# Softmax reciprocals of the sparse attention kept at full width in the weight ring, with one transpose per head pair

A Trainium2 kernel in raw Bass, reviewed for correctness before it was run.

## The reference

~~~python
import math
import jax, jax.numpy as jnp
from jax import lax
import numpy as np
D_MODEL = 1024
BATCH = 1
SEQ = 1024
DEPTH = 2
MEM_LEN = 256
A_HEADS = 8
A_HEAD_DIM = 64
IDX_HEADS = 4
IDX_DIM = 64
TOPK_MAX = 256
B_HEADS = 4
B_QK_DIM = 64
B_V_DIM = 2 * B_QK_DIM
MIX_WIDTH = A_HEADS * A_HEAD_DIM + B_HEADS * B_V_DIM
MEM_HEADS = 4
MEM_HEAD_DIM = D_MODEL // MEM_HEADS
D_FF = 2816
CONV_WIDTH = 3
ROPE_THETA = 500000.0
ROPE_FRACTION = 4
Q_BLOCK = 128
EPS = 1e-6
SPLITS = (A_HEADS * A_HEAD_DIM, A_HEAD_DIM, A_HEAD_DIM,
          IDX_HEADS * IDX_DIM, IDX_DIM, IDX_HEADS,
          2 * B_HEADS * B_QK_DIM, 2 * B_HEADS * B_QK_DIM, B_HEADS * B_V_DIM)
IN_WIDTH = sum(SPLITS)
kernel_name = 'hybrid_dsa_diffattn_convglu_trunk'
def _rms_norm(x, g):
    xf = x.astype(jnp.float32)
    y = xf * lax.rsqrt(jnp.mean(xf * xf, axis=-1, keepdims=True) + EPS)
    return (y * g.astype(jnp.float32)).astype(x.dtype)
def _rope_tables(positions, rot_dim):
    inv_freq = ROPE_THETA ** (-jnp.arange(0, rot_dim, 2, dtype=jnp.float32) / rot_dim)
    ang = positions.astype(jnp.float32)[..., None] * inv_freq
    return jnp.cos(ang), jnp.sin(ang)
def _partial_rope(t, cos, sin):
    rot = t.shape[-1] // ROPE_FRACTION
    half = rot // 2
    tr = t[..., :rot].astype(jnp.float32)
    t1, t2 = tr[..., :half], tr[..., half:]
    c = cos[:, :, None, :]
    s = sin[:, :, None, :]
    rotated = jnp.concatenate([t1 * c - t2 * s, t2 * c + t1 * s], axis=-1).astype(t.dtype)
    return jnp.concatenate([rotated, t[..., rot:]], axis=-1)
def _to_blocks(t):
    b, s = t.shape[:2]
    return t.reshape((b, s // Q_BLOCK, Q_BLOCK) + t.shape[2:]).swapaxes(0, 1)
def _from_blocks(t):
    nb, b, qb = t.shape[:3]
    return t.swapaxes(0, 1).reshape((b, nb * qb) + t.shape[3:])
def _dsa_attention(q_a, k_a, v_a, q_idx, k_idx, w_idx):
    seq = q_a.shape[1]
    n_sel = min(TOPK_MAX, seq // 4)
    key_pos = jnp.arange(seq)
    q_pos = key_pos.reshape(seq // Q_BLOCK, Q_BLOCK)
    def block(args):
        qa_b, qi_b, wi_b, qp = args
        causal = key_pos[None, :] <= qp[:, None]
        dots = jnp.einsum('bqhd,bkd->bqhk', qi_b, k_idx,
                          preferred_element_type=jnp.float32) * IDX_DIM ** -0.5
        score = jnp.einsum('bqhk,bqh->bqk', jax.nn.relu(dots),
                           wi_b.astype(jnp.float32)) * IDX_HEADS ** -0.5
        score = jnp.where(causal[None], score, -jnp.inf)
        _, sel = lax.top_k(score, n_sel)
        k_sel = jax.vmap(lambda t, i: t[i])(k_a, sel)
        v_sel = jax.vmap(lambda t, i: t[i])(v_a, sel)
        valid = sel <= qp[None, :, None]
        logits = jnp.einsum('bqhd,bqkd->bqhk', qa_b, k_sel,
                            preferred_element_type=jnp.float32) * A_HEAD_DIM ** -0.5
        logits = jnp.where(valid[:, :, None, :], logits, -jnp.inf)
        p = jax.nn.softmax(logits, axis=-1)
        return jnp.einsum('bqhk,bqkd->bqhd', p.astype(v_sel.dtype), v_sel)
    out = lax.map(block, (_to_blocks(q_a), _to_blocks(q_idx), _to_blocks(w_idx), q_pos))
    return _from_blocks(out)
def _diff_attention(q_b, k_b, v_b, lam):
    seq = q_b.shape[1]
    key_pos = jnp.arange(seq)
    q_pos = key_pos.reshape(seq // Q_BLOCK, Q_BLOCK)
    def block(args):
        qb_blk, qp = args
        causal = key_pos[None, :] <= qp[:, None]
        logits = jnp.einsum('bqhcd,bkhcd->bhcqk', qb_blk, k_b,
                            preferred_element_type=jnp.float32) * B_QK_DIM ** -0.5
        logits = jnp.where(causal, logits, -jnp.inf)
        p = jax.nn.softmax(logits, axis=-1)
        a = p[:, :, 0] - lam * p[:, :, 1]
        return jnp.einsum('bhqk,bkhe->bqhe', a.astype(v_b.dtype), v_b)
    return _from_blocks(lax.map(block, (_to_blocks(q_b), q_pos)))
def _memory_attention(xn, memn, w_q, w_kv, w_o):
    b, s, _ = xn.shape
    m = memn.shape[1]
    q = (xn @ w_q).reshape(b, s, MEM_HEADS, MEM_HEAD_DIM)
    k, v = jnp.split(memn @ w_kv, 2, axis=-1)
    k = k.reshape(b, m, MEM_HEADS, MEM_HEAD_DIM)
    v = v.reshape(b, m, MEM_HEADS, MEM_HEAD_DIM)
    logits = jnp.einsum('bqhd,bkhd->bhqk', q, k,
                        preferred_element_type=jnp.float32) * MEM_HEAD_DIM ** -0.5
    p = jax.nn.softmax(logits, axis=-1)
    o = jnp.einsum('bhqk,bkhd->bqhd', p.astype(v.dtype), v).reshape(b, s, D_MODEL)
    return o @ w_o
def _conv_glu(xn, w_gate_up, conv_w, conv_b, w_down):
    g, u = jnp.split(xn @ w_gate_up, 2, axis=-1)
    g = lax.conv_general_dilated(
        g, conv_w[:, None, :].astype(g.dtype), window_strides=(1,),
        padding=[(CONV_WIDTH - 1, 0)], dimension_numbers=('NWC', 'WIO', 'NWC'),
        feature_group_count=D_FF) + conv_b
    return (jax.nn.silu(g) * u) @ w_down
def setup_inputs(seed: int = 0) -> dict:
    key = jax.random.key(seed)
    ks = jax.random.split(key, 24)
    f32 = jnp.float32
    def nrm(k, shape, scale):
        return jax.random.normal(k, shape, f32) * scale
    def gain(k, shape):
        return 1.0 + 0.02 * jax.random.normal(k, shape, f32)
    offset = jax.random.randint(ks[2], (BATCH, 1), 0, 1024, dtype=jnp.int32)
    positions = offset + jnp.arange(SEQ, dtype=jnp.int32)[None, :]
    return {
        'x': nrm(ks[0], (BATCH, SEQ, D_MODEL), 1.0),
        'mem': nrm(ks[1], (BATCH, MEM_LEN, D_MODEL), 1.0),
        'positions': positions,
        'mix_norm_g': gain(ks[3], (DEPTH, D_MODEL)),
        'w_in': nrm(ks[4], (DEPTH, D_MODEL, IN_WIDTH), D_MODEL ** -0.5),
        'lambda_q1': nrm(ks[5], (DEPTH, B_QK_DIM), 0.1),
        'lambda_k1': nrm(ks[6], (DEPTH, B_QK_DIM), 0.1),
        'lambda_q2': nrm(ks[7], (DEPTH, B_QK_DIM), 0.1),
        'lambda_k2': nrm(ks[8], (DEPTH, B_QK_DIM), 0.1),
        'diff_norm_g': gain(ks[9], (DEPTH, B_V_DIM)),
        'w_out': nrm(ks[10], (DEPTH, MIX_WIDTH, D_MODEL), MIX_WIDTH ** -0.5),
        'mem_attn_norm_g': gain(ks[11], (DEPTH, D_MODEL)),
        'mem_norm_g': gain(ks[12], (DEPTH, D_MODEL)),
        'w_q_mem': nrm(ks[13], (DEPTH, D_MODEL, D_MODEL), D_MODEL ** -0.5),
        'w_kv_mem': nrm(ks[14], (DEPTH, D_MODEL, 2 * D_MODEL), D_MODEL ** -0.5),
        'w_o_mem': nrm(ks[15], (DEPTH, D_MODEL, D_MODEL), D_MODEL ** -0.5),
        'ffn_norm_g': gain(ks[16], (DEPTH, D_MODEL)),
        'w_gate_up': nrm(ks[17], (DEPTH, D_MODEL, 2 * D_FF), D_MODEL ** -0.5),
        'conv_w': nrm(ks[18], (DEPTH, CONV_WIDTH, D_FF), CONV_WIDTH ** -0.5),
        'conv_b': nrm(ks[19], (DEPTH, D_FF), 0.02),
        'w_down': nrm(ks[20], (DEPTH, D_FF, D_MODEL), D_FF ** -0.5),
        'final_norm_g': gain(ks[21], (D_MODEL,)),
    }
def reference(x, mem, positions, mix_norm_g, w_in, lambda_q1, lambda_k1, lambda_q2,
              lambda_k2, diff_norm_g, w_out, mem_attn_norm_g, mem_norm_g, w_q_mem,
              w_kv_mem, w_o_mem, ffn_norm_g, w_gate_up, conv_w, conv_b, w_down,
              final_norm_g):
    b, s, _ = x.shape
    split_points = [int(v) for v in np.cumsum(SPLITS)[:-1]]
    cos, sin = _rope_tables(positions, A_HEAD_DIM // ROPE_FRACTION)
    h = x
    for l in range(DEPTH):
        xn = _rms_norm(h, mix_norm_g[l])
        proj = xn @ w_in[l]
        q_a, k_a, v_a, q_i, k_i, w_i, q_b, k_b, v_b = jnp.split(proj, split_points, axis=-1)
        q_a = _partial_rope(q_a.reshape(b, s, A_HEADS, A_HEAD_DIM), cos, sin)
        k_a = _partial_rope(k_a.reshape(b, s, 1, A_HEAD_DIM), cos, sin)[:, :, 0]
        q_i = _partial_rope(q_i.reshape(b, s, IDX_HEADS, IDX_DIM), cos, sin)
        k_i = _partial_rope(k_i.reshape(b, s, 1, IDX_DIM), cos, sin)[:, :, 0]
        q_b = _partial_rope(q_b.reshape(b, s, 2 * B_HEADS, B_QK_DIM), cos, sin)
        q_b = q_b.reshape(b, s, B_HEADS, 2, B_QK_DIM)
        k_b = _partial_rope(k_b.reshape(b, s, 2 * B_HEADS, B_QK_DIM), cos, sin)
        k_b = k_b.reshape(b, s, B_HEADS, 2, B_QK_DIM)
        v_b = v_b.reshape(b, s, B_HEADS, B_V_DIM)
        out_a = _dsa_attention(q_a, k_a, v_a, q_i, k_i, w_i)
        lam_init = 0.8 - 0.6 * math.exp(-0.3 * l)
        lam = (jnp.exp(jnp.sum(lambda_q1[l].astype(jnp.float32) * lambda_k1[l].astype(jnp.float32)))
               - jnp.exp(jnp.sum(lambda_q2[l].astype(jnp.float32) * lambda_k2[l].astype(jnp.float32)))
               + lam_init)
        out_b = _diff_attention(q_b, k_b, v_b, lam)
        out_b = _rms_norm(out_b, diff_norm_g[l]) * (1.0 - lam_init)
        mixed = jnp.concatenate([out_a.reshape(b, s, -1), out_b.reshape(b, s, -1)], axis=-1)
        h = h + mixed @ w_out[l]
        h = h + _memory_attention(_rms_norm(h, mem_attn_norm_g[l]), _rms_norm(mem, mem_norm_g[l]),
                                  w_q_mem[l], w_kv_mem[l], w_o_mem[l])
        h = h + _conv_glu(_rms_norm(h, ffn_norm_g[l]), w_gate_up[l], conv_w[l], conv_b[l], w_down[l])
    return _rms_norm(h, final_norm_g)
_drawn_inputs = setup_inputs
def setup_inputs(seed=0):
    import zlib
    import numpy as np
    out = dict(_drawn_inputs(seed))
    spreads = {}
    factors = {'diff_norm_g': 3.555,
     'mem_attn_norm_g': 8.0,
     'mem_norm_g': 8.0,
     'ffn_norm_g': 3.036,
     'conv_b': 4.238,
     'final_norm_g': 2.742}
    for name, (base, spread) in spreads.items():
        noise = np.random.default_rng([zlib.crc32(name.encode()), seed]).standard_normal(out[name].shape)
        drawn = base * np.exp(spread * noise) if base else spread * noise
        out[name] = __import__('jax').numpy.asarray(drawn.astype(out[name].dtype))
    for name, factor in factors.items():
        out[name] = (out[name] * factor).astype(out[name].dtype)
    return out
~~~

## The kernel before

This version passed the check below.

Parts that the change does not touch are left out, as marked.

~~~python
from contextlib import ExitStack
import math
import numpy as np
import concourse.bass as bass
from concourse import mybir
DEPTH, T, D, MEM, F = 2, 1024, 1024, 256, 2816
P = 128
KC = D // P
NB = T // P
HALF = 512
A_HEADS, DH, I_HEADS, B_HEADS = 8, 64, 4, 4
TOPK = 256
EPS = 1e-6
NEG = -1.0e30
DN = 8
FG = [22 - 2 * DN]
NF = F // P
SEL = [qb for qb in range(NB) if (qb + 1) * P > TOPK]
SO = [P * qb * (qb + 1) // 2 for qb in range(NB)]
SC_W = P * NB * (NB + 1) // 2
HALF_ROT, REST = 8, 48
W_RA, W_RB, W_IQ, W_VA, W_KA = 14 * HALF_ROT, 16 * HALF_ROT, 5 * REST, DH + I_HEADS + REST, DH + I_HEADS
R_RA1, R_RA2, R_IQ = 0, W_RA, 2 * W_RA
R_VA = R_IQ + W_IQ
R_KB = R_VA + W_VA
R_RB1 = R_KB + 8 * REST
R_RB2 = R_RB1 + W_RB
R_QB = R_RB2 + W_RB
R_QA = R_QB + 8 * REST
C_VB = R_QA + 8 * REST
IN_W = C_VB + B_HEADS * P
G_MIX, G_MQ, G_MK, G_FF, G_DIFF = 0, 8, 16, 24, 32
G_CB, G_CW, G_LAM = 33, 33 + NF, 33 + 4 * NF
G_W = G_LAM + 4 * DH
# ... lines 35 to 46 left out
UNITS = weight_units()
U = len(UNITS)
U_AT = {(k, i): n for n, (k, i, _, _) in enumerate(UNITS)}
F0 = [2 * DN]
OM, DOWN = U_AT["om", 0], U_AT["down", (0, 0)]
PRODUCTS = [("B22", "a"), ("B11", "b"), ("X3", "a"), ("X4", "b"), ("X1", "c"), ("X6", "a"), ("X7", "b")]
NPR = len(PRODUCTS)
NQ = NPR * (NF - 1)
ND = NPR * DN
NW = NQ + ND
DN_SUMS = 2 * DN
DN_PRODUCTS = [("B22",), ("B11",), ("B12", "B22", -1), ("B21", "B11", -1), ("B11", "B12", 0), ("B21", "B22", 0), ("B11", "B22", 1)]
DN_ADDS = [[(0, 0, -1), (1, 1, 1)], [(0, 0, 1), (1, 1, -1)], [(0, 1, 1)], [(1, 0, 1)], [(1, 1, -1)], [(0, 0, -1)], [(0, 0, 1), (1, 1, -1)]]
DN_FIRST = (0, 1, NPR - 1)
SUMS = [0, 1, 4, 5, 6]
BLOCKS_AT = {m: [("X6", m)] for m in range(4)}
BLOCKS_AT.update({m: [("X4", m - 4), ("X3", m - 4)] for m in range(4, 7)})
BLOCKS_THEN = [[("X4", 3), ("X3", 3)], [("X1", k) for k in range(4)], [("X7", k) for k in range(4)]]
BLOCKS = sum((BLOCKS_AT[m] for m in range(7)), []) + sum(BLOCKS_THEN, [])
NBL = len(BLOCKS)
N_EARLY = sum(len(BLOCKS_AT[m]) for m in range(7))
# ... lines 68 to 72 left out
RAW_FIRST = [b for b in BLOCKS if b[0] in ("X1", "X3", "X4")]
SUM_FIRST = [b for b in BLOCKS if b[0][0] == "X"]
CHUNK_AT = [4, 5, 0, 1, 2, 3]
CHUNK_STEP = {4 * DN: [0, 1], 5 * DN + 6: [2, 3], 6 * DN + 4: [4, 5]}
# ... lines 77 to 81 left out
N_PROJ = U_AT["qa", 2] + 1
FIRST_ROW = {"ra": R_RA1, "iq": R_IQ, "va": R_VA, "kb": R_KB, "rb": R_RB1, "qb": R_QB, "qa": R_QA}
TILES = [n for n in range(N_PROJ) if UNITS[n][0] != "vb"]
TILE_ROW = {}
for _n in TILES:
    TILE_ROW[_n] = FIRST_ROW[UNITS[_n][0]] + sum(UNITS[_m][3] for _m in TILES if _m < _n and UNITS[_m][0] == UNITS[_n][0])
FROM_PSUM = ("qb", "qa")
# ... lines 89 to 92 left out
TILES_OF = {m: [r for r, n in enumerate(TILES) if section(n) == m] for m in range(N_PROJ + 1)}
VW_AFTER = U_AT["kb", 0]
MEM_AFTER = U_AT["iq", 1]
I_BLOCKS = {U_AT["kb", 0]: [7, 6], U_AT["kb", 1]: [5, 4], U_AT["kb", 2]: [3, 2]}
I_LAST = U_AT["kb", 2]
ROUNDS = {n: 2 for n in range(I_LAST + 2, N_PROJ)}
# ... lines 99 to 101 left out
STEPS = [(h, NB - 1 - i if h % 2 else i) for h in range(B_HEADS) for i in range(NB)]
STEP_AT = {step: u for u, step in enumerate(STEPS)}
POOL_SPLITS = range(U_AT["qb", 0], N_PROJ + 1)
B_STEPS = [u for u, (_, qb) in enumerate(STEPS) if qb < NB // 2][:32 - sum(ROUNDS.values())]
B_LATE = 3
KV_JOBS = 4 * KC
KV_B = {2: [0, 1], 3: [2, 3], 12: [4], 13: [5], 14: [6], 15: [7], 16: [8], 17: [9], 18: [10], 19: [11], 28: [12], 29: [13], 30: [14], 31: [15]}
KV_A = {1: [16, 17, 18], 2: [19, 20, 21], 8: [22, 23], 10: [24, 25], 12: [26, 27], 16: [28, 29, 30, 31]}
assert sorted(sum(KV_B.values(), []) + sum(KV_A.values(), [])) == list(range(KV_JOBS))
KV_SLOT = (N_PROJ + 1) % 2
# ... lines 112 to 153 left out
OUT_ORDER = [5, 6, 7, 4, 0, 1, 2, 3]
MEMORY = [("qm", 0), ("ssqc", 1), ("qm", 1), ("qm", 2), ("SM", 0), ("qm", 3), ("qm", 4), ("SM", 1), ("qm", 5), ("qm", 6), ("qm", 7)]
# ... lines 156 to 179 left out
JOBS = [(0, "X", tb) for tb in range(NB)] + [(l, *job) for l in range(DEPTH) for job in layer_jobs(l)]
JOBS += [(DEPTH - 1, "Y", 0), (DEPTH - 1, "ssqc", 3)] + [(DEPTH - 1, "Y", tb) for tb in range(1, NB)]
J = {name: n for n, name in enumerate(JOBS)}
assert len(J) == len(JOBS)
SETS = 4
FIRST_SEL = (B_HEADS - 1) * NB + 4
assert FIRST_SEL > B_STEPS[-1] + 1
BY_VEC, BY_ACT = SEL[:3], SEL[3:]
TAB_STEPS = 12
REFUSED = 16384.0
NORMS = 3
def program(nc, x, mem, pos, cols, gfin, w_in, w_out, w_q, w_kv, w_o, w_gu, w_dn, ident_in, vecs_in, cmask_in, h_spill, qk_spill, v_spill, cs_spill, act_spill, xm_spill, kv_spill, rows_sum, cols_sum, out):
    f32, f32r, i32, i16, u16, u8, i8 = (mybir.dt.float32, mybir.dt.float32r, mybir.dt.int32, mybir.dt.int16, mybir.dt.uint16, mybir.dt.uint8, mybir.dt.int8)
    ALU, ACT, AX = mybir.AluOpType, mybir.ActivationFunctionType, mybir.AxisListType
    ctx = ExitStack()
    with ctx:
# ... lines 196 to 198 left out
        KB = 1024
        XH, XL, RING, TAB, HB, AB = 0, 32 * KB, 64 * KB, 88 * KB, 96 * KB, 128 * KB
        AB_W = 18496
        CONST = AB + AB_W * 4
# ... lines 203 to 208 left out
        tok_out = at("tok_out", [P, NB, D], f32, XL)
        raw = [at(f"raw{s}", [P, KC * P], f32, RING + 4 * KB * s) for s in range(2)]
        w_hi = [at(f"w_hi{s}", [P, KC * P], f32r, RING + 8 * KB + 4 * KB * s) for s in range(2)]
        w_lo = [at(f"w_lo{s}", [P, KC * P], f32r, RING + 16 * KB + 4 * KB * s) for s in range(2)]
        cos_t = at("cos_t", [P, T], f32, TAB)
        sin_t = at("sin_t", [P, T], f32, TAB + 4 * KB)
        h_t = at("h_t", [P, KC, T], f32, HB)
        mixed = at("mixed", [P, KC, T], f32, HB)
        q_idx = at("q_idx", [P, 4, T], f32r, HB)
        k_idx = at("k_idx", [P, 2, T], f32r, HB + 16 * KB)
        relu_b = at("relu_b", [P, 2, T], f32, HB + 24 * KB)
        stack_at = [HB, XL]
        q_b = [at(f"q_b{s}", [P, 2, T], f32r, stack_at[s]) for s in range(2)]
        k_b = [at(f"k_b{s}", [P, 2, 2, T], f32r, stack_at[s] + 8 * KB) for s in range(2)]
        v_pair = at("v_pair", [P, 2, T], f32, HB + 24 * KB)
        v_b = [v_pair[:, s, :] for s in range(2)]
        out_b = at("out_b", [P, B_HEADS, NB, P], f32, XH)
        pt_b = at("pt_b", [P, NB, HALF], f32, XH + 16 * KB)
        xmore = at("xmore", [P, 2, T], f32, XL + 24 * KB)
        off = [0]
        def ab(name, shape, dt=f32, start=None):
# ... lines 230 to 236 left out
        score = ab("score", [P, SC_W], start=0)
        va = ab("va", [P, NB, DH])
        wi = ab("wi", [P, NB, I_HEADS])
        xb_at = off[0]
# ... lines 241 to 255 left out
        k_low_rest = ab("k_low_rest", [P, sc_w - lw], u16, start=AB_W - (sc_w - lw) // 2)
        k_low_first = at("k_low_first", [P, lw], u16, TAB + 1152)
        kv_st = at("kv_st", [P, 2, MEM], f32, TAB + 1984)
        fr = [raw[KV_SLOT], at("fr1", [P, KC * P], f32, TAB + 4 * KB)]
        mask_row = at("mask_row", [P, T], f32, RING + 4 * KB * (1 - KV_SLOT))
        xm = [at(f"xm{b}", [P, KC * P], f32, RING + KB * (8 + 8 * b + 4 * KV_SLOT)) for b in range(2)]
        tie_next = ab("tie_next", [P, T], start=xb_at)
        rank_next = ab("rank_next", [P, T])
        tie_first, rank_first = at("tie_first", [P, T], f32, HB), at("rank_first", [P, T], f32, HB + 4 * KB)
        nt_at = 12 * T
        mem_tok = ab("mem_tok", [P, 2, D], start=512)
# ... lines 267 to 274 left out
        vm_hi = ab("vm_hi", [P, KC, MEM], f32r, start=nt_at + 3 * T + 64)
        vm_lo = at("vm_lo", [P, KC, MEM], f32r, TAB)
        sq = ab("sq", [P, 2, T], start=nt_at)
        acc = ab("acc", [P, T], start=nt_at + 2 * T + 64)
        rstd_f = at("rstd_f", [P, T], f32, TAB + 4 * KB)
        rstds = {0: rstd_in, 2: rstd_f}
        act_hi = ab("act_hi", [P, 6, T], f32r, start=0)
# ... lines 282 to 289 left out
        gu_raw = [[ab("gate_e", [P, KC * P]), ab("up_e", [P, KC * P])], raw]
        w_sum = [at(f"w_sum{k}", [P, HALF], f32, TAB + 2 * KB * k) for k in range(2)]
        ang = ab("ang", [P, T], start=0)
        turns_i = ab("turns_i", [P, T], i32)
# ... lines 294 to 296 left out
        neg_ang = ab("neg_ang", [P, T])
        lam_vec = ab("lam_vec", [P, DEPTH, 4 * DH])
        lam_j = ab("lam_j", [P, 2, DH])
        sq_tok = ab("sq_tok", [P, T])
        coff = [CONST]
        def cst(name, shape, dt=f32):
            t = at(name, shape, dt, coff[0])
            coff[0] += (int(np.prod(shape[1:])) * (1 if dt == u8 else 4) + 31) // 32 * 32
            return t
        ident_r, cmask_r = cst("ident_r", [P, P], f32r), cst("cmask_r", [P, P], f32r)
        ident, cmask = ident_r[:, :].bitcast(f32), cmask_r[:, :].bitcast(f32)
        ones = cst("ones", [P, P])
        vecs = cst("vecs", [P, 1])
        gf = cst("gf", [P, KC])
        packs = cst("packs", [P, DEPTH, G_LAM])
        eps = cst("eps", [P, 1])
        lam_s, lam_e, lam = cst("lam_s", [P, 2 * DEPTH]), cst("lam_e", [P, 2 * DEPTH]), cst("lam", [P, DEPTH])
        g_diff = cst("g_diff", [P, DEPTH])
        rcol_l, rcol = cst("rcol_l", [P, NB]), cst("rcol", [P, NB])
        junk = [cst(f"junk{k}", [P, (BY_VEC[-1 - k] + 1) * P], u8) for k in range(2)]
        kept = at("kept", [P, HALF], f32, coff[0])
        above = cst("above", [P, sum(qb + 1 for qb in BY_ACT) * P], u8)
        nsel = len(SEL)
        thr_i = cst("thr_i", [P, nsel], i32)
        nv = len(BY_VEC)
        search_at = TAB + 512
        (probe, base_p, over, need, below, keys_n, refused, fewest) = (
            at(n, [P, nsel], f32, search_at + 32 * k) for k, n in enumerate(("probe", "base_p", "over", "need", "below", "keys_n", "refused", "fewest")))
        (top, below_zero, low_scale, low_bias, low) = (
            at(n, [P, nsel], f32, search_at + 320 + 32 * k) for k, n in enumerate(("top", "below_zero", "low_scale", "low_bias", "low")))
        top_i, low_i, key, flip = (at(n, [P, nsel], i32, search_at + 480 + 32 * k) for k, n in enumerate(("top_i", "low_i", "key", "flip")))
        cnt, ties_ok = cst("cnt", [P, nsel]), cst("ties_ok", [P, nsel])
        nbb, smb = (cst(n, [P, 2, 2]) for n in ("nbb", "smb"))
        rcb = at("rcb", [P, B_HEADS * NB, 2], f32, TAB)
        ratio = cst("ratio", [P, 2])
        ssb, rsb = (at(n, [P, B_HEADS * NB], f32, TAB + 256 + 128 * k) for k, n in enumerate(("ssb", "rsb")))
        mxa, nba, sma, rca = (cst(n, [P, 2, 4]) for n in ("mxa", "nba", "sma", "rca"))
        rc_pair = at("rc_pair", [P, 2, 4, 2], f32, TAB + 1920)
        qs, nqs = cst("qs", [P, NB]), cst("nqs", [P, NB])
        rcol_m, qs_m, nqs_m = (cst(n, [P, NB]) for n in ("rcol_m", "qs_m", "nqs_m"))
        sq_junk = cst("sq_junk", [P, 4, P], u8)
        signs = above[:, :].bitcast(i8)
        mxm, nbm, rcm = mxa, nba, rca
        smm = [sma, cst("sma_odd", [P, 2, 4])]
        ssm, sdm, rsm = (cst(n, [P, 2]) for n in ("ssm", "sdm", "rsm"))
        assert base + coff[0] <= nc.sbuf_usable_end, (base + coff[0], nc.sbuf_usable_end)
        thr = thr_i[:, :].bitcast(f32)
        ps = [ctx.enter_context(nc.psum_tensor(f"ps{s}", [P, T], f32)) for s in range(SETS)]
        sems = {}
        def sem(name):
            sems[name] = ctx.enter_context(nc.semaphore(name))
            return sems[name]
        const_dma, ident_dma, pos_dma, const_done, tab_step, out_dma = (
            sem(n) for n in ("const_dma", "ident_dma", "pos_dma", "const_done", "tab_step", "out_dma"))
        x_dma = [sem(f"x_dma{tb}") for tb in range(NB)]
        full = [sem(f"full{s}") for s in range(SETS)]
        drained = [sem(f"drained{s}") for s in range(SETS)]
        w_dma = [sem(f"w_dma{s}") for s in range(2)]
        (hi_done, lo_done, sq_done, acc_done, y_done, xhi_done, xlo_done, pack_dma, spill_dma, mem_dma,
         dve_step, src_done, idx_done, exb_done, xm_done, kvhi_done, kvlo_done, qmhi_done, pthi_done, rcolm_ready, sum_pool, xm_out, ab_ready, rca_ready,
         rstd_ready, exa_done, va_copied, root_done, lam_step, ms_done, memn_done, out_read, nbm_ready, pm_ready,
         gate_c, conv_done, silu_done, ahi_done, alo_done, rsm_done, sum_done, phi_done, plo_done, product_done, first_kept, second_read, c12_read, c21_read, gate_done, ga_done, xraw_done, xsum_done, up_read, qhi_done, qlo_done, vb_read, v_out, idx_dma, idx_rest, qa_dma, probe_done, count_done, low_done, thr_done, halves_go,
         cs_out, cs_in, rcol_step, rcol_ready, xs_read, scaled) = (sem(n) for n in (
             "hi_done", "lo_done", "sq_done", "acc_done", "y_done", "xhi_done", "xlo_done", "pack_dma", "spill_dma",
             "mem_dma", "dve_step", "src_done", "idx_done",
             "exb_done", "xm_done", "kvhi_done", "kvlo_done", "qmhi_done", "pthi_done", "rcolm_ready", "sum_pool", "xm_out", "ab_ready", "rca_ready", "rstd_ready", "exa_done", "va_copied", "root_done", "lam_step", "ms_done",
             "memn_done", "out_read", "nbm_ready", "pm_ready", "gate_c", "conv_done", "silu_done",
             "ahi_done", "alo_done", "rsm_done", "sum_done", "phi_done", "plo_done", "product_done", "first_kept", "second_read", "c12_read", "c21_read", "gate_done", "ga_done", "xraw_done", "xsum_done", "up_read", "qhi_done", "qlo_done", "vb_read", "v_out", "idx_dma", "idx_rest",
             "qa_dma", "probe_done", "count_done", "low_done", "thr_done", "halves_go", "cs_out", "cs_in", "rcol_step", "rcol_ready", "xs_read", "scaled"))
        stack_dma = [sem(f"stack_dma{k}") for k in range(2)]
# ... lines 367 to 386 left out
        NR = len(TILES)
        per_layer = {
            spill_dma: 16 * KC, src_done: NR - 6, qhi_done: NR, qlo_done: NR, vb_read: 2,
            hi_out[0]: 8 * NR, hi_out[1]: 8 * NR, lo_out[0]: 8 * NR, lo_out[1]: 8 * NR,
            idx_done: len(SEL) * I_HEADS, exb_done: 2 * B_HEADS * NB, ab_ready: B_HEADS * NB, exa_done: 8 * NB,
            rca_ready: 2 * NB, va_copied: NB, root_done: 1, out_read: KC - 1, nbm_ready: 8, pm_ready: 8,
            gate_c: NF, conv_done: 2 * NF, silu_done: NF, scaled: NF - 1, ahi_done: FG[0], alo_done: FG[0], rsm_done: B_HEADS,
            sum_done: len(SUMS) * (NF - 1) - 2, phi_done: NW, plo_done: NW, product_done: (NPR - 2) * (NF - 1), first_kept: NF - 1, second_read: NF - 1,
# ... lines 395 to 405 left out
        X_MIX, X_OUT, X_QM, X_FF = 0, KC, 2 * KC, 3 * KC
# ... lines 407 to 546 left out
        def _(sp):
# ... lines 548 to 562 left out
            def load_queries(dst, first_rows, heads, done, t=slice(0, T)):
                for part in range(2):
                    load(dst, DH * part, part, first_rows, heads, done, t)
            def load_keys(dst, first_rows, heads, done):
                for part in range(2):
                    for half in range(2):
                        load(dst[part], DH * half, part, first_rows, heads, done, slice(0, T))
            def load_index():
                after(sp, spill_dma, 16 * KC)
# ... lines 572 to 713 left out
            for g in range(DEPTH * U):
# ... lines 715 to 725 left out
                else:
                    tensor, c0 = {"out": (w_out, P * i), "qm": (w_q, P * i),
                                  "om": (w_o, P * i), "gate": (w_gu, P * i), "up": (w_gu, F + P * i)}[kind]
                    src = tensor[l, :, c0:c0 + c]
                if n == DOWN:
                    load_pairs()
# ... lines 732 to 857 left out
        def _(act):
            now["layer"] = 0
            A = nc.scalar.activation
# ... lines 861 to 981 left out
            for l in range(DEPTH):
# ... lines 983 to 1016 left out
                def index_relus(blocks, c):
                    for qb in blocks:
                        w = (qb + 1) * P
                        for h in range(I_HEADS):
                            job = ("I", qb, h)
                            wait_full(act, job)
                            after(act, idx_done, c - 1 if c >= 2 else 0)
                            A(relu_b[:, c % 2, 0:w], bank(job)[:, 0:w], ACT.Relu, scale=DH ** -0.5 * I_HEADS ** -0.5).then_inc(drained_of(job), 1)
                            c += 1
                    return c
# ... lines 1027 to 1039 left out
                for n in range(1, N_PROJ + 1):
# ... lines 1041 to 1046 left out
                    if n == VW_AFTER + 1:
                        job = ("TVW",)
                        wait_full(act, job)
                        cols_vw = bank(job)[:, :].rearrange("p (t d) -> p t d", d=P)
                        A(va[:, :, :], cols_vw[:, :, 0:DH], ACT.Copy)
                        A(wi[:, :, :], cols_vw[:, :, DH:DH + I_HEADS], ACT.Copy).then_inc(drained_of(job), 1)
                        after(act, spill_dma, 16 * KC)
                    seen = index_relus(I_BLOCKS.get(n - 1, [])[:1], seen)
# ... lines 1055 to 1080 left out
                for ev in a_events():
                    v = units.index((ev[1], ev[2])) if ev[0] in ("SA", "TA") else None
                    if ev[0] == "SA":
# ... lines 1084 to 1086 left out
                        A(p_a[:, g, i, 0:n], p_a[:, g, i, 0:n], ACT.Exp, scale=-1.0, bias=nba[:, v % 2, i:i + 1],
                          accum_out=sma[:, v % 2, i:i + 1]).then_inc(exa_done, 1)
                        if (v, i) == (0, 3):
                            root_heads()
# ... lines 1091 to 1295 left out
        def _(dve):
            now["layer"] = 0
            V = nc.vector
# ... lines 1299 to 1397 left out
            for l in range(DEPTH):
                for i in range(2):
                    a, c = 2 * DH * i, 2 * l + i
                    V.tensor_tensor_reduce(out=lam_j[:, i, :], in0=lam_vec[:, l, a:a + DH], in1=lam_vec[:, l, a + DH:a + 2 * DH], scale=1.0,
                                           scalar=0.0, op0=ALU.mult, op1=ALU.add, accum_out=lam_s[:, c:c + 1]).then_inc(lam_step, 1)
                    dve.wait_ge(lam_step, c + 1)
# ... lines 1404 to 1410 left out
            for l in range(DEPTH):
# ... lines 1412 to 1421 left out
                def query_scales():
                    dve.wait_ge(rcol_ready, l + 1)
                    mark(V.tensor_scalar(qs[:, :], rcol[:, :], DH ** -0.5, None, ALU.mult))
                    mark(V.tensor_scalar(nqs[:, :], rcol[:, :], -DH ** -0.5, None, ALU.mult))
                def first_masks():
                    link(V.memset(score[:, 0:SO[SEL[0]]], 0.0))
# ... lines 1428 to 1508 left out
                def memory_gains():
                    for b in range(2):
                        job = ("TM0", b)
                        wait_full(dve, job)
                        for m in range(DEPTH):
                            ins = V.tensor_tensor(xm_st[m][:, b, :].rearrange("p (k t) -> p k t", t=P), bank(job)[:, :].rearrange("p (k t) -> p k t", t=P),
                                                  packs[:, m, G_MK:G_MK + KC].unsqueeze(2).to_broadcast([P, KC, P]), ALU.mult)
                            ins.then_inc(xm_done if m == 0 else drained_of(job), 1)
                def index_scores(blocks, c):
# ... lines 1518 to 1592 left out
                for u in range(B_HEADS * NB + 1):
# ... lines 1594 to 1602 left out
                            job = ("S", h, qb, c)
                            wait_full(dve, job)
                            if u == 0:
                                after(dve, mask_ready, 2)
                            V.tensor_tensor_reduce(out=exps(2 * u + c)[:, 0:n], in0=bank(job)[:, 0:n], in1=mask_row[:, T - n:T],
                                                   scale=nqs[:, qb:qb + 1], scalar=3.0e38, op0=ALU.add, op1=ALU.min,
                                                   accum_out=nbb[:, u % 2, c:c + 1]).then_inc(drained_of(job), 1)
                    if u:
                        w = (STEPS[u - 1][1] + 1) * P
                        after(dve, exb_done, 2 * u)
                        k = (u - 1) % 2
                        link(V.reciprocal(rcb[:, u - 1, :], smb[:, k, :]))
                        link(V.scalar_tensor_tensor(ratio[:, k:k + 1], smb[:, k, 0:1], lam[:, l:l + 1], rcb[:, u - 1, 1:2], ALU.mult, ALU.mult))
                        e0, e1 = exps(2 * u - 2)[:, 0:w], exps(2 * u - 1)[:, 0:w]
                        V.scalar_tensor_tensor(e0, e1, ratio[:, k:k + 1], e0, ALU.mult, ALU.add).then_inc(ab_ready, 1)
                    if u - 1 in B_STEPS:
                        next_probes()
                    if u in B_STEPS:
                        start_round()
                    if u - 1 == B_STEPS[-1]:
                        threshold()
                    if u - FIRST_SEL in range(5):
                        selection(len(SEL) - 1, u - FIRST_SEL)
                    if u == B_HEADS * NB:
                        for j in KV_B.get(u - 1, []):
                            keep_memory(j)
                units = a_units()
                def invert_sums(v):
                    qb, g = units[v]
                    after(dve, exa_done, 4 * v + 4)
                    if qb < NB - 2:
                        wait_full(dve, ("VA", qb + 2))
                    V.reciprocal(rc_pair[:, qb % 2, :, g], sma[:, v % 2, :]).then_inc(rca_ready, 1)
                def scale_values(qb):
                    job = ("VA", qb)
                    after(dve, va_copied, NB - qb)
                    part = mixed[:, 0:4, qb * P:(qb + 1) * P]
                    V.tensor_tensor(part, part, bank(job)[:, HALF:T].rearrange("p (t q) -> p t q", q=P), ALU.mult).then_inc(drained_of(job), 1)
                def scale_head(h):
                    if h == 0:
                        after(dve, root_done, 1)
                        link(V.reciprocal(rsb[:, :], ssb[:, :]))
                    V.tensor_tensor(out_b[:, h, :, :], out_b[:, h, :, :], rsb[:, h * NB:(h + 1) * NB].unsqueeze(2).to_broadcast([P, NB, P]),
                                    ALU.mult).then_inc(rsm_done, 1)
                for ev in a_events():
                    v = units.index((ev[1], ev[2])) if ev[0] in ("SA", "TA") else None
                    if ev[0] == "SA":
                        _, qb, g, i = ev
                        n = (qb + 1) * P
                        if v >= 2 and i == 0:
                            wait_full(dve, a_transposes(*units[v - 2])[-1])
                        if i == 0 and g == 0 and qb in SEL:
                            dve.wait_ge(dve_step, chosen[SEL.index(qb)])
                        wait_full(dve, ev)
                        V.tensor_tensor_reduce(out=p_a[:, g, i, 0:n], in0=bank(ev)[:, 0:n], in1=score[:, SO[qb]:SO[qb] + n],
                                               scale=nqs[:, qb:qb + 1], scalar=3.0e38, op0=ALU.add, op1=ALU.min,
                                               accum_out=nba[:, v % 2, i:i + 1]).then_inc(drained_of(ev), 1)
                        if v and i == 1:
                            invert_sums(v - 1)
                        first = 1 if qb == NB - 1 else 3
                        if qb - 1 in SEL and first <= 4 * g + i < first + 5:
                            if (v, i) == (0, first):
                                wait_full(dve, ("T", *STEPS[-1]))
                            selection(SEL.index(qb - 1), 4 * g + i - first)
                        if v == 1:
# ... lines 1668 to 1708 left out
                def mem_normalise(h):
                    for c in range(2):
                        wait_drained(dve, ("SM", h, c))
                        link(V.reciprocal(rcm[:, c, :], smm[h % 2][:, c, :]))
                        V.tensor_tensor(pm_at(h, c)[:, :, :], pm_at(h, c)[:, :, :], rcm[:, c, :].unsqueeze(2).to_broadcast([P, 4, MEM]),
                                        ALU.mult).then_inc(pm_ready, 1)
                for kind, i in MEMORY:
# ... lines 1716 to 1926 left out
            for tb in range(1, NB, 2):
                job = ("Y", tb)
                wait_full(dve, job)
                V.tensor_scalar(tok_out[:, tb, :], bank(job)[:, :], rcol[:, tb:tb + 1], None, ALU.mult).then_inc(drained_of(job), 1)
        @block.tensor
        def _(pe):
            now["layer"] = 0
            M = nc.tensor.matmul
# ... lines 1935 to 2005 left out
            def turn(job, src, tb):
                dst = claim(job)
                for k in range(KC):
                    ins = nc.tensor.transpose(dst[:, k * P:(k + 1) * P], src(k), ident)
                ins.then_inc(full_of(job), 1)
            def turn_rows():
# ... lines 2012 to 2014 left out
                for tb in range(NB):
                    ins = nc.tensor.transpose(dst[:, tb * P:(tb + 1) * P], rcol[:, tb:tb + 1].to_broadcast([P, P]), ident)
                ins.then_inc(full_of(job), 1)
            def scores(dst, q, k_hi, k_lo, n, last=True):
# ... lines 2019 to 2027 left out
            for l in range(DEPTH):
# ... lines 2029 to 2038 left out
                for n in range(1, N_PROJ):
# ... lines 2040 to 2044 left out
                    if l == 0 and n == MEM_AFTER:
                        for b in range(2):
# ... lines 2047 to 2049 left out
                            for k in range(KC):
                                ins = nc.tensor.transpose(dst[:, k * P:(k + 1) * P], mem_tok[:, b, k * P:(k + 1) * P], ident)
                            ins.then_inc(full_of(job), 1)
                    if n == VW_AFTER:
# ... lines 2054 to 2056 left out
                        for tb in range(NB):
                            ins = nc.tensor.transpose(dst[:, tb * P:tb * P + W_KA], y[TILES.index(U_AT["va", 0]) % 2][0:W_KA, tb * P:(tb + 1) * P],
                                                      ident[0:W_KA, 0:W_KA])
                        ins.then_inc(full_of(job), 1)
                        after(pe, idx_dma, 16 * 18)
# ... lines 2062 to 2068 left out
                def turn_differences(dst, h, qb):
                    u = STEP_AT[h, qb]
                    after(pe, ab_ready, u + 1)
                    for k in range(qb + 1):
                        ins = nc.tensor.transpose(dst[:, k * P:(k + 1) * P], exps(2 * u)[:, k * P:(k + 1) * P], ident)
                    return ins
                def times_values(dst, h, qb):
# ... lines 2076 to 2103 left out
                for ev in a_events():
                    if ev[0] == "KV":
                        project_memory(ev[1])
                        continue
                    dst = claim(ev)
                    if ev[0] == "SA":
                        _, qb, g, i = ev
                        if ev == ("SA", NB - 1, 1, 3):
                            after(pe, qa_last, 16 * 6)
                        ins = scores(dst, q_a[:, 2 * i + g, qb * P:(qb + 1) * P], k_a[:, 0, :], k_a[:, 1, :], (qb + 1) * P)
                    elif ev[0] == "T":
                        ins = turn_differences(dst, ev[1], ev[2])
                    elif ev[0] == "V":
                        ins = times_values(dst, ev[1], ev[2])
                    elif ev[0] == "TB":
                        h = ev[1]
                        after(pe, rsm_done, h + 1)
                        for qb in range(NB):
                            ins = nc.tensor.transpose(dst[:, qb * P:(qb + 1) * P], out_b[:, h, qb, :], ident)
                    elif ev[0] == "TA":
                        _, qb, g, k0 = ev
                        after(pe, exa_done, 4 * units.index((qb, g)) + 4)
                        for k in range(k0, min(k0 + 2, qb + 1)):
                            for i in range(4):
                                a = (k - k0) * HALF + i * P
                                ins = nc.tensor.transpose(dst[:, a:a + P], p_a[:, g, i, k * P:(k + 1) * P], ident)
                    elif ev[0] == "VA":
                        qb = ev[1]
                        for k in range(qb + 1):
                            for g in range(2):
                                if k % 2 == 0:
                                    wait_drained(pe, ("TA", qb, g, k))
                                M(dst[DH * g:DH * g + DH, 0:HALF], va[:, k, :], pt_a[:, 1 - g, k, :], start=(k == 0), stop=(k == qb))
                        after(pe, rca_ready, 2 * (NB - qb))
                        for i in range(4):
                            for g in (1, 0):
                                m = DH * g + DH
                                ins = nc.tensor.transpose(dst[0:m, HALF + i * P:HALF + (i + 1) * P], rc_pair[:, qb % 2, i, g:g + 1].to_broadcast([P, m]), ident)
                    ins.then_inc(full_of(ev), 1)
                for m in range(KC):
                    project(U_AT["out", m], ready=(lambda k: after(pe, xlo_done, KC + k + 1)) if m == 0 else None, order=OUT_ORDER if m == 0 else None,
                            chunk_read=out_read if m == KC - 1 else None)
                def mem_scores(h):
                    after(pe, kvlo_done, h // 2 + 1)
                    for d in range(2):
                        wait_drained(pe, ("unit", U_AT["qm", 2 * h + d]))
                    for c in range(2):
                        job = ("SM", h, c)
                        dst = claim(job)
                        for i in range(4):
                            t, to = slice((4 * c + i) * P, (4 * c + i + 1) * P), dst[:, i * MEM:(i + 1) * MEM]
                            for d in range(2):
                                slot, k = (2 * h + d) % 4, 2 * h + d
                                M(to, q_hi[:, slot, t], km_hi[:, k, :], start=(d == 0), stop=False)
                                M(to, q_hi[:, slot, t], km_lo[:, k, :], start=False, stop=False)
                                ins = M(to, q_lo[:, slot, t], km_hi[:, k, :], start=False, stop=(d == 1))
                        ins.then_inc(full_of(job), 1)
                for kind, i in MEMORY:
                    if kind == "qm":
                        project(U_AT["qm", i], ready=(lambda k: after(pe, xlo_done, X_QM + k + 1)) if i == 0 else None)
                    elif kind == "ssqc":
                        ssq_columns(i)
                    elif kind == "SM":
                        mem_scores(i)
                    elif kind == "TM":
                        for b in range(2):
                            job = ("TM", i, b)
                            dst = claim(job)
                            after(pe, pm_ready, 2 * i + 2)
                            for qb in range(NB):
                                ins = nc.tensor.transpose(dst[:, qb * P:(qb + 1) * P], pm_at(i, qb // 4)[:, qb % 4, b * P:(b + 1) * P], ident)
                            ins.then_inc(full_of(job), 1)
                    else:
# ... lines 2177 to 2241 left out
def kernel(x, mem, positions, mix_norm_g, w_in, lambda_q1, lambda_k1, lambda_q2, lambda_k2, diff_norm_g, w_out,
# ... lines 2243 to 2257 left out
    qa, ka, va, qi, ki, wi, qb, kb, vb = np.split(np.arange(IN_W), np.cumsum([512, 64, 64, 256, 64, 4, 512, 512]))
    heads = {k: v.reshape(-1, DH) for k, v in dict(qa=qa, ka=ka, qi=qi, ki=ki, qb=qb, kb=kb).items()}
    def columns(names, a, b):
        return [heads[k][:, a:b].reshape(-1) for k in names]
    order = []
    for a in (0, HALF_ROT):
        order += columns(("ki", "qi", "ka", "kb"), a, a + HALF_ROT)
    order += columns(("ki", "qi"), 2 * HALF_ROT, DH) + [va, wi] + columns(("ka", "kb"), 2 * HALF_ROT, DH)
    for a in (0, HALF_ROT):
        order += columns(("qb", "qa"), a, a + HALF_ROT)
    order = np.concatenate(order + columns(("qb", "qa"), 2 * HALF_ROT, DH) + [vb])
    ident = np.eye(P, dtype=np.float32)
    causal = np.where(np.arange(P)[None, :] <= np.arange(P)[:, None], 0.0, NEG).astype(np.float32)
    arrays = {
        "x": x, "mem": mem, "pos": np.repeat(np.asarray(positions), P, axis=0), "cols": cols, "gfin": fm(final_norm_g),
        "w_in": np.asarray(w_in)[:, :, order], "w_out": w_out, "w_q": w_q_mem, "w_kv": w_kv_mem, "w_o": w_o_mem, "w_gu": w_gate_up, "w_dn": w_down,
        "ident": ident, "vecs": freq[:, None], "cmask": causal,
    }
    arrays = {f"in_{k}": np.ascontiguousarray(v) for k, v in arrays.items()}
    nc = bacc.Bacc("TRN2", target_bir_lowering=False, num_devices=1)
    args = [nc.dram_tensor(k, a.shape, mybir.dt.from_np(a.dtype), kind="ExternalInput").ap() for k, a in arrays.items()]
    spill = nc.dram_tensor("h_spill", (KC, P, T), mybir.dt.float32, kind="Internal").ap()
    qk_spill = nc.dram_tensor("qk_spill", (2, C_VB, T), mybir.dt.float32, kind="Internal").ap()
    v_spill = nc.dram_tensor("v_spill", (B_HEADS, P, T), mybir.dt.float32, kind="Internal").ap()
    act_spill = nc.dram_tensor("act_spill", (NF, P, T), mybir.dt.float32, kind="Internal").ap()
    xm_spill = nc.dram_tensor("xm_spill", (DEPTH, 2, P, D), mybir.dt.float32, kind="Internal").ap()
    kv_spill = nc.dram_tensor("kv_spill", (2 * KC, P, MEM), mybir.dt.float32, kind="Internal").ap()
    rows_sum = nc.dram_tensor("rows_sum", (DEPTH, DN * P, D), mybir.dt.float32, kind="Internal").ap()
    cols_sum = nc.dram_tensor("cols_sum", (DEPTH, 2 * DN * P, HALF), mybir.dt.float32, kind="Internal").ap()
    out = nc.dram_tensor("out", (1, T, D), mybir.dt.float32, kind="ExternalOutput").ap()
    cs_spill = nc.dram_tensor("cs_spill", (P, 2, T), mybir.dt.float32, kind="Internal").ap()
# ... lines 2289 to 2292 left out
~~~

## The change

The change shortens the PE work that turns the softmax reciprocals of the sparse (A) heads into rows. DVE now writes each reciprocal already repeated over the 64 columns of its head group into a [P, 2, 4, P] tile. One full 128-column transpose per `i` then replaces two transposes of broadcast columns. The wider tile needs 4 KB per partition and takes a slot of the weight ring that the second output-projection unit fills only later.

~~~diff
--- before.py
+++ after.py
@@ -330,9 +330,9 @@
         rcb = at("rcb", [P, B_HEADS * NB, 2], f32, TAB)
         ratio = cst("ratio", [P, 2])
         ssb, rsb = (at(n, [P, B_HEADS * NB], f32, TAB + 256 + 128 * k) for k, n in enumerate(("ssb", "rsb")))
         mxa, nba, sma, rca = (cst(n, [P, 2, 4]) for n in ("mxa", "nba", "sma", "rca"))
-        rc_pair = at("rc_pair", [P, 2, 4, 2], f32, TAB + 1920)
+        rc_wide = at("rc_wide", [P, 2, 4, P], f32, RING + 8 * KB + 4 * KB * (U_AT["out", 1] % 2))
         qs, nqs = cst("qs", [P, NB]), cst("nqs", [P, NB])
         rcol_m, qs_m, nqs_m = (cst(n, [P, NB]) for n in ("rcol_m", "qs_m", "nqs_m"))
         sq_junk = cst("sq_junk", [P, 4, P], u8)
         signs = above[:, :].bitcast(i8)
@@ -1631,9 +1631,9 @@
                     qb, g = units[v]
                     after(dve, exa_done, 4 * v + 4)
                     if qb < NB - 2:
                         wait_full(dve, ("VA", qb + 2))
-                    V.reciprocal(rc_pair[:, qb % 2, :, g], sma[:, v % 2, :]).then_inc(rca_ready, 1)
+                    V.reciprocal(rc_wide[:, qb % 2, :, DH * g:DH * g + DH], sma[:, v % 2, :].unsqueeze(2).to_broadcast([P, 4, DH])).then_inc(rca_ready, 1)
                 def scale_values(qb):
                     job = ("VA", qb)
                     after(dve, va_copied, NB - qb)
                     part = mixed[:, 0:4, qb * P:(qb + 1) * P]
@@ -2135,11 +2135,9 @@
                                     wait_drained(pe, ("TA", qb, g, k))
                                 M(dst[DH * g:DH * g + DH, 0:HALF], va[:, k, :], pt_a[:, 1 - g, k, :], start=(k == 0), stop=(k == qb))
                         after(pe, rca_ready, 2 * (NB - qb))
                         for i in range(4):
-                            for g in (1, 0):
-                                m = DH * g + DH
-                                ins = nc.tensor.transpose(dst[0:m, HALF + i * P:HALF + (i + 1) * P], rc_pair[:, qb % 2, i, g:g + 1].to_broadcast([P, m]), ident)
+                            ins = nc.tensor.transpose(dst[:, HALF + i * P:HALF + (i + 1) * P], rc_wide[:, qb % 2, i, :], ident)
                     ins.then_inc(full_of(ev), 1)
                 for m in range(KC):
                     project(U_AT["out", m], ready=(lambda k: after(pe, xlo_done, KC + k + 1)) if m == 0 else None, order=OUT_ORDER if m == 0 else None,
                             chunk_read=out_read if m == KC - 1 else None)
~~~

## The check

The check is the build for the chip, then a run in the instruction-level simulator with its race detector on. The run must end, and the outputs must be finite and agree with the reference within bounds. The ways it can end:

A. it passes
B. a data race: two accesses to the same memory (SBUF, PSUM or DRAM) that nothing orders, a PSUM bank conflict among them
C. a semaphore race: a wait that different increments can meet, or an increment or clear that is not ordered with a wait and can change what the wait sees
D. deadlock or hang: instructions wait on each other for ever, whether the build finds the cycle, the simulator stops, or the run times out
E. NaN or inf turns up in an output or on the way
F. wrong values: finite, but they differ from the reference by more than the check allows
G. a read of memory that was never written or still holds another tile's data, or an access out of bounds
H. the build refuses the kernel: no space, an operand or instruction that the hardware rules do not allow, or a check of the builder such as low-precision accumulation
I. the chip stops the program with an error

## The review, before the run

**Arithmetic of the new form.** Before, `g = 1` wrote rows 0:128 and `g = 0` then overwrote rows 0:64. Rows 0–63 therefore held group 0 and rows 64–127 group 1. Now DVE fills columns `DH * g:DH * g + DH` and one transpose gives the same rows. `sma[:, v % 2, :].unsqueeze(2).to_broadcast([P, 4, DH])` matches the [P, 4, 64] output. Safe.

**PSUM.** `dst[:, HALF + i * P:...]` for i = 0..3 covers columns 512–1023, the second bank of the set. The value matmuls stay in columns 0:HALF. All four blocks are written in full, so `scale_values` reads nothing unwritten. Safe.

**Counts.** `rca_ready` still gets one increment per (qb, g), 16 per layer. PE still waits for `2 * (NB - qb)`, so both column halves exist before the transpose.

**Reuse by parity.** `qb % 2` is rewritten only after `wait_full(dve, ("VA", qb + 2))`, and that increment sits on the last transpose. Safe within the tile.

**Shape and dtype rules.** The transpose is a [128, 128] fp32 input against `ident`, with start partition 0 everywhere. The zero-step DVE input is an ordinary broadcast. Nothing for the build to refuse.

**Placement.** This deserves the least trust. `rc_wide` is 2·4·128·4 = 4096 bytes at `RING + 8 * KB + 4 * KB * (U_AT["out", 1] % 2)`, exactly `w_hi[U_AT["out", 1] % 2]`. Another tile lives in that ring: `xm[b]` at `RING + KB * (8 + 8 * b + 4 * KV_SLOT)`, with `KV_SLOT = (N_PROJ + 1) % 2`.

`N_PROJ` is the unit after `("qa", 2)`. `POOL_SPLITS` runs through unit `N_PROJ`, which fits `("out", 0)` being that unit and already split before attention. `("out", 1)` is then `N_PROJ + 1`, the two parities agree, and `rc_wide` occupies the bytes of `xm[0]`. If the parities differed, the tile would fall on the other `w_hi` slot, where the split weights of `("out", 0)` appear to wait.

**Is `xm[0]` dead by then?** It appears not. `KV_B` places jobs 0–15 in the B steps. `KV_A = {1: [16, 17, 18], 2: [19, 20, 21], ... 16: [28, 29, 30, 31]}` places the other 16 inside `a_events`, where PE runs `project_memory(ev[1])`. With 16 column tiles and two memory blocks, 32 jobs read most naturally as (tile, block), so jobs 16–31 still need block 0. Only an order that finishes block 0 in jobs 0–15 would free it; that code is not shown.

**What orders the two?** `invert_sums(0)` runs when DVE reaches unit v = 1, i = 1. It waits on `exa_done` from ACT and, for qb < 6, on `("VA", qb + 2)`. Neither wait names a KV job. PE reads `xm[0]` for jobs 16–21 around units 1 and 2, and for jobs 28–31 at the end while DVE inverts the last sums. A full wait on a score job orders only the KV reads issued before that job. Nothing visible makes DVE wait for the last KV read.

The old 256-byte `rc_pair` at `TAB + 1920` stopped just before `kv_st` at `TAB + 1984` (64 floats are 256 bytes only if the tile's neighbours are free during A, which the passing version implies). The move gave up that private place without adding a wait.

If every pair happened to be ordered through PSUM drains, block 0 would still hold reciprocals in place of normalised memory. Keys or values of 128 memory tokens would be wrong, finite and large enough to fail.

**Second exposure.** The split of `("out", 1)` writes `w_hi` of that slot. Its old guard had to cover the last `xm` read, not the last `("VA", 0)` transpose. That VA job may come after job 31, which leaves another possible unordered pair.

The race detector should report an unordered DVE write against a PE read before any output comparison.

A 17%, B 58%, C 1%, D 2%, E 2%, F 17%, G 2%, H 1%, I 0%.

Forecast: B

## The result

The version read memory that it had not written, or went out of bounds.

~~~text
RuntimeError: Attempt to read data for sbuf tensor xm0_99 (id: 56) accessed memory that's potentially conflicting with
  - rc_wide_189 (line 198, 
~~~

## The repair

A later version passed the same check. Against the failing version:

~~~diff
--- before.py
+++ after.py
@@ -325,19 +325,19 @@
         (top, below_zero, low_scale, low_bias, low) = (
             at(n, [P, nsel], f32, search_at + 320 + 32 * k) for k, n in enumerate(("top", "below_zero", "low_scale", "low_bias", "low")))
         top_i, low_i, key, flip = (at(n, [P, nsel], i32, search_at + 480 + 32 * k) for k, n in enumerate(("top_i", "low_i", "key", "flip")))
         cnt, ties_ok = cst("cnt", [P, nsel]), cst("ties_ok", [P, nsel])
         nbb, smb = (cst(n, [P, 2, 2]) for n in ("nbb", "smb"))
         rcb = at("rcb", [P, B_HEADS * NB, 2], f32, TAB)
         ratio = cst("ratio", [P, 2])
         ssb, rsb = (at(n, [P, B_HEADS * NB], f32, TAB + 256 + 128 * k) for k, n in enumerate(("ssb", "rsb")))
         mxa, nba, sma, rca = (cst(n, [P, 2, 4]) for n in ("mxa", "nba", "sma", "rca"))
-        rc_wide = at("rc_wide", [P, 2, 4, P], f32, RING + 8 * KB + 4 * KB * (U_AT["out", 1] % 2))
+        rc_wide = at("rc_wide", [P, 2, 4, P], f32, AB + (xb_at + 2 * T) * 4)
         qs, nqs = cst("qs", [P, NB]), cst("nqs", [P, NB])
         rcol_m, qs_m, nqs_m = (cst(n, [P, NB]) for n in ("rcol_m", "qs_m", "nqs_m"))
         sq_junk = cst("sq_junk", [P, 4, P], u8)
         signs = above[:, :].bitcast(i8)
         mxm, nbm, rcm = mxa, nba, rca
         smm = [sma, cst("sma_odd", [P, 2, 4])]
         ssm, sdm, rsm = (cst(n, [P, 2]) for n in ("ssm", "sdm", "rsm"))
         assert base + coff[0] <= nc.sbuf_usable_end, (base + coff[0], nc.sbuf_usable_end)
         thr = thr_i[:, :].bitcast(f32)
~~~

## Why

**The overlap.** The change gave `rc_wide` the address `RING + 8 * KB + 4 * KB * (U_AT["out", 1] % 2)`. Its shape `[P, 2, 4, P]` in f32 takes 2·4·128·4 = 4096 bytes per partition.

The tile `xm[b]` stands at `RING + KB * (8 + 8 * b + 4 * KV_SLOT)`. For b = 0 that is `RING + 8 * KB + 4 * KB * KV_SLOT`, and `KC * P` floats are also 4096 bytes. Both tiles start at 8 KB or at 12 KB of the ring, so they coincide completely or not at all. The message names `xm0_99` and `rc_wide_189` as conflicting, so the two parities are equal and the tiles share every byte. That agrees with `KV_SLOT = (N_PROJ + 1) % 2` if `("out", 1)` is unit `N_PROJ + 1`.

**The lifetimes.** `xm` feeds the memory key and value projection. `KV_B` places jobs 0 to 15 in the B steps. `KV_A` places jobs 16 to 31 among the A events, where PE calls `project_memory(ev[1])`. `rc_wide` is written in the same stretch, by `invert_sums`, first when DVE reaches `if v and i == 1:` with v = 1.

The waits in `2 * (NB - qb)` and `NB - qb` show that the blocks run from qb = 7 down. The pair for qb = 7 therefore writes index 1, the upper 2 KB of `xm[0]`. The pair for qb = 6 writes the lower 2 KB. Once both pairs are done, nothing of the normalised memory is left there.

A later read of `xm[0]` then touches bytes that now belong to `rc_wide`. The simulator refuses it with "Attempt to read data for sbuf tensor xm0_99 (id: 56) accessed memory that's potentially conflicting with".

**Why the old tile was safe.** `rc_pair` held 2·4·2·4 = 64 bytes at `TAB + 1920` and ended exactly at `kv_st`, `TAB + 1984`. The wide tile is 64 times larger and could not stay there, hence the move.

**The repair.** One line changes: `rc_wide` goes to `AB + (xb_at + 2 * T) * 4`. `tie_next` begins at `xb_at` and `rank_next` follows, each `T` floats, so the new place begins where `rank_next` ends, outside the ring. The memory tokens are no longer overwritten. This cures the fault and does not merely quiet the check. The broadcast `V.reciprocal`, the single transpose per `i` and every semaphore are the same in the failing and the passing version, so none of them was at fault.

**Not settled.** The message as printed stops after "line 198, ". The engine, the instruction, the KV job and the layer of the refused read are unknown. The body of `project_memory` and the exact place of each `KV_A` job are left out above, so PE as the reader is an inference. It is also open whether semaphores happened to order that read after the write. If some pairs were unordered, a race was present too, but the run stopped on the read. What else uses the new place in AB at other times is left out; only the later pass shows it is free when needed.

## On a chip

Yes. On a chip the reciprocals would replace the normalised memory in `xm[0]`, and any projection reading it afterwards would yield wrong but finite keys or values for memory block 0, with no error raised by the overlap itself. This rests on the addresses and the schedule in the code and on the tool message; no chip run is shown.

## The review in hindsight

The review named the cause: `rc_wide` on the bytes of `xm[0]`, still needed by the `KV_A` jobs while `invert_sums` writes. It chose the wrong letter.

The step that went wrong is "The race detector should report an unordered DVE write against a PE read before any output comparison." Just before, it had weighed wrong values for the case "If every pair happened to be ordered through PSUM drains", and it discussed no other way to fail. Two tiles declared over the same bytes have a third outcome. The simulator refuses a read like this one through the old tile once the new one has written there, even when a semaphore orders the two. A tile filled before the intruder writes and read after it, with no refill between, points to that refusal. The review had both halves, the early write and the late jobs 28–31, and gave G only 2%.

There is also an arithmetic slip. The "old 256-byte `rc_pair`" is 2·4·2 floats, 64 bytes, which fits exactly between `TAB + 1920` and `TAB + 1984`. No hedge about an overlap with `kv_st` was needed.

## What to carry to other kernels

When a small scratch tile is widened and moved, work out its new byte range and list every tile declared over that range, not only the one whose slot was borrowed. For each, find the last read in the schedule and check that some wait makes it finish before the first write of the newcomer. Check also that the newcomer's last read finishes before that tile is next filled. A semaphore that merely puts a read of the old contents after the newcomer's write does not help: the data is gone, and here the simulator refused the read itself.
